# A change to a kernel

A Trainium2 kernel in Tile for eight cores. Each change is traced through the code before it is run; then its result is given, and at the end why.

## The inputs

From the reference program:

~~~python
D_MODEL = 1024
BATCH = 1
SEQ = 256
DEPTH = 2
HEAD_DIM = 64
ROT_DIM = HEAD_DIM // 4
ROPE_THETA = 500000.0
QBLOCK = 128
EPS = 1e-6
MLA_HEADS = 8
MLA_Q_RANK = 256
MLA_KV_RANK = 128
MLA_NOPE = 64
MLA_ROPE = 32
MLA_V = 64
DIL_GROUPS = ((128, 1), (512, 4), (2048, 16))
DIL_HEADS = 4
DSA_HEADS = 8
IDX_HEADS = 8
IDX_DIM = 64
TOPK_MAX = 256
IN_SIZES = (MLA_Q_RANK, MLA_KV_RANK, MLA_ROPE,
            3 * DIL_HEADS * HEAD_DIM, 3 * DIL_HEADS * HEAD_DIM, 3 * DIL_HEADS * HEAD_DIM,
            DSA_HEADS * HEAD_DIM, HEAD_DIM, HEAD_DIM, IDX_HEADS * IDX_DIM, IDX_DIM, IDX_HEADS)
C_IN = sum(IN_SIZES)
N_BRANCH = 3
N_GROUPS = 4
EXPERTS_PER_GROUP = 8
N_EXPERTS = N_GROUPS * EXPERTS_PER_GROUP
TOP_K_SUB = 2
D_EXPERT = 256
kernel_name = "hybrid_mla_dilated_dsa_hmoe_deepnorm"
F32 = jnp.float32
_drawn_inputs = setup_float32
def setup_float32(seed: int = 0) -> dict:
    key = jax.random.key(0)
    ks = jax.random.split(key, 24)
    L, D = DEPTH, D_MODEL
    beta = (8 * DEPTH) ** -0.25
    def nrm(k, shape, scale):
        return jax.random.normal(k, shape, F32) * scale
    return {
        "x": nrm(ks[0], (BATCH, SEQ, D), 1.0),
        "w_in": nrm(ks[1], (L, D, C_IN), D ** -0.5),
        "q_norm_g": 1.0 + nrm(ks[2], (L, MLA_Q_RANK), 0.01),
        "w_uq": nrm(ks[3], (L, MLA_Q_RANK, MLA_HEADS * (MLA_NOPE + MLA_ROPE)), MLA_Q_RANK ** -0.5),
        "kv_norm_g": 1.0 + nrm(ks[4], (L, MLA_KV_RANK), 0.01),
        "w_ukv": nrm(ks[5], (L, MLA_KV_RANK, MLA_HEADS * (MLA_NOPE + MLA_V)), MLA_KV_RANK ** -0.5),
        "w_gate": nrm(ks[6], (L, D, N_BRANCH * D), D ** -0.5),
        "b_gate": nrm(ks[7], (L, N_BRANCH * D), 0.01),
        "w_a": nrm(ks[8], (L, MLA_HEADS * MLA_V, D), beta * (MLA_HEADS * MLA_V) ** -0.5),
        "w_b": nrm(ks[9], (L, DIL_HEADS * HEAD_DIM, D), beta * (DIL_HEADS * HEAD_DIM) ** -0.5),
        "w_c": nrm(ks[10], (L, DSA_HEADS * HEAD_DIM, D), beta * (DSA_HEADS * HEAD_DIM) ** -0.5),
        "w_o": nrm(ks[11], (L, D, D), beta * D ** -0.5),
        "ln1_g": 1.0 + nrm(ks[12], (L, D), 0.01),
        "ln1_b": nrm(ks[13], (L, D), 0.01),
        "w_group": nrm(ks[14], (L, D, N_GROUPS), D ** -0.5),
        "b_group": nrm(ks[15], (L, N_GROUPS), 0.01),
        "w_sub": nrm(ks[16], (L, D, N_EXPERTS), D ** -0.5),
        "b_sub": nrm(ks[17], (L, N_EXPERTS), 0.01),
        "w1": nrm(ks[18], (L, N_EXPERTS, D, D_EXPERT), D ** -0.5),
        "w3": nrm(ks[19], (L, N_EXPERTS, D, D_EXPERT), D ** -0.5),
        "w2": nrm(ks[20], (L, N_EXPERTS, D_EXPERT, D), beta * D_EXPERT ** -0.5),
        "ln2_g": 1.0 + nrm(ks[21], (L, D), 0.01),
        "ln2_b": nrm(ks[22], (L, D), 0.01),
    }
def setup_float32(seed=0):
    import zlib
    import numpy as np
    out = dict(_drawn_inputs(seed))
    spreads = {}
    factors = {'q_norm_g': 8.0,
     'kv_norm_g': 8.0,
     'b_gate': 8.0,
     'ln1_g': 3.029,
     'ln1_b': 2.994,
     'b_group': 7.02,
     'b_sub': 8.0,
     'ln2_g': 3.394,
     'ln2_b': 3.534}
    for name, (base, spread) in spreads.items():
        noise = np.random.default_rng([zlib.crc32(name.encode()), seed]).standard_normal(out[name].shape)
        drawn = base * np.exp(spread * noise) if base else spread * noise
        out[name] = jnp.asarray(drawn.astype(out[name].dtype))
    for name, factor in factors.items():
        out[name] = (out[name] * factor).astype(out[name].dtype)
    return out
def setup_inputs():
    return {k: jnp.asarray(v).astype(jnp.bfloat16) for k, v in setup_float32(0).items()}
~~~

## The kernel

This version passes the check below. Parts that the changes do not touch are left out, as marked.

~~~python
import numpy as np
import ml_dtypes
from concourse import mybir
import concourse.bass as bass
from concourse.expressions import smin, smax
G = [list(range(8))]
AF = mybir.ActivationFunctionType
OP = mybir.AluOpType
AX = mybir.AxisListType
BF = mybir.dt.bfloat16
F16 = mybir.dt.float16
F32 = mybir.dt.float32
ALPHA = 4.0 ** 0.25
NEG = -1.0e30
SENT = -3.0e38
EPS = 1e-6
K = 1024
ORDER = """
J1 M1 J2 P1 J3 M2 J4 M3 P2 M4 P3 J5 M5 T M6 T M7 T M8 P4 K1 T M9 M10 C1 X T T M11 M12 T K2 M13 T T G1 K3 M14 T M15 C2 M16 M17 T M18
D1 S1 T C3 T T M20 T T J22 M19 M21 D2 S2 D3 D4 G2 M22 S3 M23 D5 S4 k2 G3 L M24 M25 D6 S5 k2 S6 M26 D7 M27 D8 M28 S7 k3 B1 S8 B2 B3 k5
"""
DEEP = 1
DPT = 1
WAITS = 8
CORES = ("core_a", "core_b", "hbm")
def input_shard_spec():
    return {
        "w_gate": (None, None, CORES),
        "b_gate": (None, CORES),
        "w1": (None, CORES, None, None),
        "w3": (None, CORES, None, None),
        "w2": (None, CORES, None, None),
    }
def rope_tables():
    t = np.arange(256, dtype=np.float64)
    inv_p = 500000.0 ** (-np.arange(0, 16, 2, dtype=np.float64) / 16)
    inv_m = 500000.0 ** (-np.arange(0, 32, 2, dtype=np.float64) / 32)
    ap = t[:, None] * inv_p[None]
    am = t[:, None] * inv_m[None]
    return np.cos(ap), np.sin(ap), np.cos(am), np.sin(am)
# ... lines 41 to 90 left out
def kernel(tc, ins, outs):
# ... lines 92 to 105 left out
    with es:
# ... lines 107 to 110 left out
        reg = es.enter_context(tc.sbuf_pool(name="reg", bufs=1))
# ... lines 112 to 115 left out
        def ps(name, dt=F32, n=512):
            return psp.tile([128, n], dt, name=name, tag="mm")
        def ps2(name):
            return psa.tile([128, 1024], F32, name=name, tag="acc")
        xn = reg.tile([128, 2, 1024], BF, name="xn", offset=0)
        nc.sync.dma_start(out=xn[:], in_=ins["x"][0].rearrange("(a p) d -> p a d", p=128))
        cc = cst.tile([128, const_np.shape[1]], F16, name="cc")
        nc.sync.dma_start(out=cc[:], in_=d_const[:, :])
        def C(k):
            o, n = off[k]
            return cc[:, o:o + n]
        W = [dict(), dict()]
        R = {}
        chain = []
        touched = {}
        def bulk(o, i):
            d = nc.sync.dma_start(out=o, in_=i)
            if len(chain) > DEEP:
                tc.add_manual_dep(d.ins, chain[-1 - DEEP].ins.name, mybir.DependencyInfo(mybir.DependencyClass.Sync, mybir.DependencyReason.DATA), reason="pacing")
            chain.append(d)
        def touch(dst, src):
            if src is not None and touched.get(id(src), 0) <= DEEP:
                touched[id(src)] = touched.get(id(src), 0) + 1
                nc.gpsimd.tensor_copy(dst, src)
        def load_proj(l, gate=None):
            win = wp2.tile([128, 8, 384], BF, name="win")
            touch(win[0:1, 0, 0:1], gate)
            src = ins["w_in"][l].rearrange("(k p) c -> p k c", p=128)
            bulk(win[:, :, 0:256], src[:, :, bass.ds(qstart, 256)])
            bulk(win[:, :, 256:384], src[:, :, bass.ds(vstart, 128)])
            W[l]["win"] = win
        def load_idx(l, gate=None):
            wx = wp2.tile([128, 8, 712], BF, name="wx")
            touch(wx[0:1, 0, 0:1], gate)
            touch(wx[0:1, 4, 0:1], gate)
            for k in range(0, 8, 4):
                bulk(wx[:, k:k + 4], ins["w_in"][l].rearrange("(k p) c -> p k c", p=128)[:, k:k + 4, 3232:3944])
            W[l].update(wx=wx)
        def prep_idx(l):
            wx = W[l]["wx"]
            wik = wp2.tile([128, 8, 2, 2, 64], BF, name="wik")
            for i, c in ((1, 640), (0, 0)):
                for j in range(2):
                    nc.gpsimd.tensor_copy(wik[:, :, i, j, :], wx[:, :, c:c + 64])
            W[l].update(wik=wik)
            wl = W[l]["wl"]
            nc.gpsimd.tensor_copy(wl[:, :, 416:432], wl[:, :, 400:416])
            nc.gpsimd.tensor_copy(wl[:, :, 432:448], wl[:, :, 384:400])
        def load_gate(l, gate=None):
            wg = wp2.tile([128, 8, 384], BF, name="wg")
            touch(wg[0:1, 0, 0:1], gate)
            bulk(wg[:], ins["w_gate"][l].rearrange("(k p) c -> p k c", p=128))
            W[l].update(wg=wg)
        def load_mla(l, gate=None):
            wl = wp2.tile([128, 8, 448], BF, name="wl")
            touch(wl[0:1, 0, 0:1], gate)
            bulk(wl[:, :, 0:416], ins["w_in"][l].rearrange("(k p) c -> p k c", p=128)[:, :, 0:416])
            W[l].update(wl=wl)
        def load_up(l, gate=None):
            wuq = wp1.tile([128, 2, 768], BF, name="wuq")
            touch(wuq[0:1, 0, 0:1], gate)
            bulk(wuq[:], ins["w_uq"][l].rearrange("(k p) c -> p k c", p=128))
            wukv = wp1.tile([128, 1024], BF, name="wukv")
            touch(wukv[0:1, 0:1], gate)
            bulk(wukv[:], ins["w_ukv"][l])
            W[l].update(wuq=wuq, wukv=wukv)
        def prep_mla(l):
            wl, wuq, wukv = (W[l][n_] for n_ in ("wl", "wuq", "wukv"))
            wkv = wp2.tile([128, 2, 8, 64], BF, name="wkv")
# ... lines 185 to 190 left out
            wkT = wp2.tile([128, 4, 128], BF, name="wkT")
            nc.scalar.copy(wkT[:].rearrange("p m d -> p (m d)"), psX[:, 0:512])
            wqn = wp2.tile([128, 2, 8, 64], BF, name="wqn")
            wqr = wp2.tile([128, 2, 2, 8, 32], BF, name="wqr")
# ... lines 195 to 200 left out
        def load_router(l, gate=None):
            wr = wp2.tile([128, 8, 36], BF, name="wr")
            br = wp2.tile([32, 36], BF, name="br")
            touch(wr[0:1, 0, 0:1], gate)
            touch(wr[0:1, 0, 4:5], gate)
            touch(br[0:1, 0:1], gate)
            touch(br[0:1, 4:5], gate)
            nc.sync.dma_start(out=wr[:, :, 0:4], in_=ins["w_group"][l].rearrange("(k p) c -> p k c", p=128))
            nc.sync.dma_start(out=wr[:, :, 4:36], in_=ins["w_sub"][l].rearrange("(k p) c -> p k c", p=128))
            nc.sync.dma_start(out=br[:, 0:4], in_=ins["b_group"][l:l + 1].to_broadcast([32, 4]))
            nc.sync.dma_start(out=br[:, 4:36], in_=ins["b_sub"][l:l + 1].to_broadcast([32, 32]))
            W[l].update(wr=wr, br=br)
        def load_out(l, gate=None):
            wabc = wp1.tile([128, 10, 1024], BF, name="wabc")
            wo = wp1.tile([128, 8, 1024], BF, name="wo")
            for k, (a, b) in {"w_a": (0, 4), "w_b": (4, 6), "w_c": (6, 10)}.items():
                touch(wabc[0:1, a, 0:1], gate)
                bulk(wabc[:, a:b], ins[k][l].rearrange("(k p) c -> p k c", p=128))
            for h in range(2):
                touch(wo[0:1, 4 * h, 0:1], gate)
                bulk(wo[:, 4 * h:4 * h + 4], ins["w_o"][l, 512 * h:512 * h + 512].rearrange("(k p) c -> p k c", p=128))
            W[l].update(wabc=wabc, wo=wo)
        def load_moe13(l, gate=None):
            w1 = wp1.tile([128, 4, 8, 256], BF, name="w1")
            w3 = wp1.tile([128, 4, 8, 256], BF, name="w3")
            for e in range(4):
                touch(w1[0:1, e, 0, 0:1], gate)
                touch(w3[0:1, e, 0, 0:1], gate)
                bulk(w1[:, e], ins["w1"][l, e].rearrange("(k p) c -> p k c", p=128))
                bulk(w3[:, e], ins["w3"][l, e].rearrange("(k p) c -> p k c", p=128))
            W[l].update(w1=w1, w3=w3)
        def load_moe2(l, gate=None):
            w2 = wp1.tile([128, 4, 2, 1024], BF, name="w2")
            for e in range(4):
                touch(w2[0:1, e, 0, 0:1], gate)
                bulk(w2[:, e], ins["w2"][l, e].rearrange("(k p) c -> p k c", p=128))
            W[l].update(w2=w2)
        identb = cst.tile([128, 128], BF, name="identb")
        nc.vector.tensor_copy(identb[:], C("ident"))
        load_idx(0)
        wz = cst.tile([128, 512], BF, name="wz")
# ... lines 242 to 246 left out
        mk = cst.tile([128, 4, 256], BF, name="mk")
        nc.sync.dma_start(out=mk[:], in_=d_mask[bass.ds(pid128, 128)].rearrange("p (a t) -> p a t", a=4))
        eye = cst.tile([128, 128], F32, name="eye")
        nc.sync.dma_start(out=eye[:], in_=d_eye[:, :])
        load_router(0)
        vb = cst.tile([128, 128], BF, name="vb")
# ... lines 253 to 258 left out
        onesD = cst.tile([128, 3, 128], F32, name="onesD")
# ... lines 260 to 262 left out
        ones32 = cst.tile([32, 128], F16, name="ones32")
        nc.vector.memset(ones32[:], 1.0)
        QBd = cst.tile([128, 3, 256], F16, name="QBd")
        QBc = cst.tile([128, 2, 128], F16, name="QBc")
        QBi = cst.tile([128, 2, 128], F16, name="QBi")
        QBq = cst.tile([128, 2, 4, 2, 32], F16, name="QBq")
        slots = cst.tile([128, 256], F16, name="slots")
        nc.gpsimd.iota(slots[:], [[1, 256]], base=1, channel_multiplier=0, allow_small_or_imprecise_dtypes=True)
        p97 = cst.tile([32, 1], F32, name="p97")
        nc.gpsimd.iota(p97[:], [[0, 1]], base=97, channel_multiplier=1, allow_small_or_imprecise_dtypes=True)
        place = cst.tile([32, 2, 224], F16, name="place")
        nc.vector.tensor_scalar(place[:, 0], slots[0:32, 0:224], p97[:], None, OP.is_equal)
        nc.vector.tensor_scalar(place[:, 1], slots[0:32, 0:224], p97[:], None, OP.is_ge)
        c3 = cst.tile([32, 8, 8], F16, name="c3")
        nc.vector.memset(c3[:], 0.0)
        rep = cst.tile([64, 128], F32, name="rep")
# ... lines 279 to 281 left out
        xg = act.tile([128, 8, 256], F16, name="xg")
# ... lines 283 to 287 left out
        x16 = act.tile([128, 8, 32], F16, name="x16")
        nc.vector.tensor_copy(x16[:], xg[:, :, bass.ds(pid32, 32)])
        ax = act.tile([128, 8, 32], F32, name="ax")
# ... lines 291 to 293 left out
        pv = cst.tile([128, 128], F32, name="pv")
        nc.vector.tensor_copy(pv[:], vps[:, 0:128])
        hb = cst.tile([128, 6], F32, name="hb")
        nc.vector.tensor_scalar(hb[:], pv[:, 64:70], 0.5, None, OP.mult)
        def bcast(o, i, how, pat):
            with tc.collective(replica_groups=G, shared_outs=[o], sems=1) as c:
                inc = c.remote_dma_broadcast_einops(o, i, remote_sem=c.sems[0], **{how: pat})
                c.wait_inc(c.sems[0], inc, acquire=[o])
        def gather_x(x16):
            xg_ = act.tile([128, 8, 256], F16, name="xg")
            bcast(xg_[:].rearrange("p t (r c) -> p t r c", r=8), x16[:], "repeat", "R p t c -> S p t R c")
            return xg_
        I32 = mybir.dt.int32
        def newton(v, n, name, R_):
            y = tmp.tile([128, n], F32, name="rsy" + name)
            t = tmp.tile([128, n], F32, name="rst" + name)
# ... lines 310 to 319 left out
        def rsqrt(v, n, name):
            for _ in newton(v, n, name, R):
                pass
            return R["rs" + name]
        def layer_norm(rr, goff, boff, l, after):
            nc.scalar.activation(rr[:, 1], rr[:, 0], AF.Square)
            red = tmp.tile([128, 2, 32], F32, name="red")
# ... lines 327 to 332 left out
            mu = tmp.tile([128, 32], F32, name="mu")
            nc.vector.tensor_copy(mu[:], sp_[:, 0:32])
            msq = tmp.tile([128, 32], F32, name="msq")
            nc.vector.tensor_mul(msq[:], mu[:], mu[:])
            var = tmp.tile([128, 32], F32, name="var")
            nc.vector.scalar_tensor_tensor(var[:], sp_[:, 32:64], EPS, msq[:], OP.add, OP.subtract)
            rstd = rsqrt(var[:], 32, "l")
            xc = reg.tile([128, 8, 32], F32, name="xc", offset=25 * K)
# ... lines 341 to 344 left out
            x16 = act.tile([128, 8, 32], F16, name="x16")
            nc.vector.tensor_add(x16[:], xc[:], bb)
            xo = act.tile([128, 8, 32], F32, name="xo")
            nc.vector.tensor_add(xo[:], xc[:], bb)
            ax_ = act.tile([128, 8, 32], F32, name="ax")
            nc.scalar.mul(ax_[:], xo[:], ALPHA)
            return x16, xo, ax_
        def softmax2(psS, name, out, dt=F16):
            nm = tmp.tile([128, 2], F32, name="nm" + name)
            nc.vector.tensor_reduce(nm[:], psS, AX.X, OP.max, negate=True)
            yield
            P = reg.tile([128, 2, 256], dt, name="P" + name, offset=20 * K if name == "a" else 24 * K)
            sm = tmp.tile([128, 2], F32, name="sm" + name)
# ... lines 358 to 360 left out
            rs = tmp.tile([128, 2], F32, name="rs" + name)
# ... lines 362 to 366 left out
        def transposed(P, name, dt=F16):
            psT = ps("psT" + name, dt, 512)
            idn = C("ident") if dt == F16 else eye[:]
            for q in range(2):
                for k in range(2):
                    nc.tensor.transpose(psT[:, (2 * q + k) * 128:(2 * q + k + 1) * 128], P[:, q, k * 128:(k + 1) * 128], idn)
            PT = reg.tile([128, 2, 2, 128], dt, name="PT" + name, offset=22 * K if name == "a" else 25 * K)
            nc.scalar.copy(PT[:].rearrange("p q k c -> p (q k c)"), psT[:, 0:512])
            return PT
        warm = psw.tile([128, 512], F32, name="warm")
        def keep(n):
            for _ in range(n):
                nc.tensor.matmul(warm[:], lhsT=identb[:], rhs=wz[:], start=True, stop=True)
        own = bass.ds(pid32, 32)
        hs = [slice(0, 64), slice(64, 128)]
        def input_proj(l, xg, x16):
            win = W[l]["win"]
            P4 = act.tile([128, 512], F16, name="P4")
# ... lines 385 to 388 left out
            A16 = reg.tile([128, 512], F16, name="A16", offset=16 * K)
# ... lines 390 to 395 left out
            V4 = act.tile([128, 2, 128], F16, name="V4")
            nc.scalar.copy(V4[:].rearrange("p k d -> p (k d)"), pv_[:, 0:256])
            VA = reg.tile([128, 8, 2, 128], F16, name="VA", offset=8 * K)
# ... lines 399 to 401 left out
            tt1 = reg.tile([128, 512], F16, name="tt1", offset=17 * K)
            tt2 = reg.tile([128, 512], F16, name="tt2", offset=20 * K)
# ... lines 404 to 409 left out
            PA = reg.tile([128, 8, 2, 256], F16, name="PA", offset=0)
# ... lines 411 to 415 left out
        def sparse_key(l, xg):
# ... lines 417 to 420 left out
            K16 = reg.tile([128, 256], F16, name="K16", offset=21 * K)
# ... lines 422 to 426 left out
            K1 = reg.tile([128, 256], F16, name="K1", offset=21 * K + 512)
            K2 = reg.tile([128, 256], F16, name="K2", offset=27 * K + 512)
# ... lines 429 to 431 left out
            ckd = tmp.tile([128, 256], F16, name="ckd")
# ... lines 433 to 435 left out
        def gates(l, xg):
            wg = W[l]["wg"]
            Gs = act.tile([128, 8, 3, 32], F32, name="Gs")
# ... lines 439 to 447 left out
            GT = act.tile([128, 8, 3, 32], F32, name="GT")
# ... lines 449 to 451 left out
        def indexer(l, xg, x16):
# ... lines 453 to 463 left out
            J16 = tmp.tile([128, 384], F16, name="J16")
            nc.scalar.copy(J16[:], psJ[:, 0:384])
            iw8 = tmp.tile([8, 32], F16, name="iw8")
# ... lines 467 to 471 left out
            J1 = reg.tile([128, 384], F16, name="J1", offset=22 * K)
            J2 = reg.tile([128, 384], F16, name="J2", offset=23 * K)
# ... lines 474 to 477 left out
            ik = tmp.tile([128, 256], F16, name="ik")
# ... lines 479 to 486 left out
            rel = reg.tile([128, 2, 256], F32, name="rel", offset=24 * K)
# ... lines 488 to 492 left out
            iW = tmp.tile([128, 2, 128], F32, name="iW")
# ... lines 494 to 500 left out
            sc = tmp.tile([128, 256], F32, name="sc")
            nc.vector.tensor_add(sc[:], psS[:, 0:256], mk[:, 0])
            m8 = tmp.tile([128, 8], F32, name="m8")
# ... lines 504 to 509 left out
            sb = tmp.tile([128, 256], BF, name="sb")
# ... lines 511 to 513 left out
        def split(psO, o0, n, OH):
            v = psO[:, 0:n * 64].rearrange("p (m b c) -> p m b c", b=2, c=32)
            for h in range(2):
                nc.scalar.copy(OH[hs[h], o0:o0 + n, 0], v[hs[h], :, h, :])
            yield
            for h in range(2):
                nc.vector.tensor_sub(OH[hs[h], o0:o0 + n, 1], v[hs[h], :, h, :], OH[hs[h], o0:o0 + n, 0])
            yield
        def mla_rope_key(l, xg):
# ... lines 523 to 527 left out
            kr2 = reg.tile([64, 256], F32, name="kr2", offset=13 * K + 256)
# ... lines 529 to 532 left out
            kr = reg.tile([128, 256], F32, name="kr", offset=14 * K + 256)
# ... lines 534 to 536 left out
        def mla(l, xg, x16, OH):
# ... lines 538 to 544 left out
            lat = reg.tile([128, 320], F32, name="lat", offset=12 * K)
            nc.scalar.copy(lat[:], psN[:, 0:320])
            sq = reg.tile([128, 320], F32, name="sq", offset=26 * K)
# ... lines 548 to 554 left out
            vk = tmp.tile([128, 34], F32, name="vk")
# ... lines 556 to 560 left out
            nq = reg.tile([128, 64], F32, name="nq", offset=15 * K + 256)
# ... lines 562 to 564 left out
            nh = tmp.tile([128, 2, 64], F16, name="nh")
# ... lines 566 to 573 left out
            ck = tmp.tile([128, 256], F32, name="ck")
# ... lines 575 to 578 left out
            def qmm(o, w):
                n = 0
                for k in range(2):
                    for j in range(2):
                        nc.tensor.matmul(o, lhsT=w[:, k].rearrange("p h d -> p (h d)"), rhs=nh[:, j, 32 * k:32 * k + 32], start=(n == 0), stop=(n == 3))
                        n += 1
# ... lines 585 to 596 left out
            q1 = tmp.tile([128, 2, 2, 32], F32, name="q1")
# ... lines 598 to 601 left out
            QR = reg.tile([128, 2, 4, 32], F32, name="QR", offset=18 * K)
# ... lines 603 to 610 left out
            QA = reg.tile([128, 256], F32, name="QA", offset=19 * K)
# ... lines 612 to 624 left out
            ckT = tmp.tile([128, 2, 128], F32, name="ckT")
# ... lines 626 to 634 left out
            ol = tmp.tile([128, 2, 256], F16, name="ol")
            nc.scalar.copy(ol[:, 0], psOl[:, 0:256])
            yield
            nc.vector.tensor_sub(ol[:, 1], psOl[:, 0:256], ol[:, 0])
            yield
            psOa = ps("psOa")
            for m in range(4):
                for j in range(2):
                    nc.tensor.matmul(psOa[:, m * 64:(m + 1) * 64], lhsT=wkv[:, 1, 2 * m:2 * m + 2].rearrange("p h d -> p (h d)"),
                                     rhs=ol[:, j, m * 64:(m + 1) * 64], start=(j == 0), stop=(j == 1))
            yield from split(psOa, 0, 4, OH)
        def dilated(OH):
            pa, VA = R["pa"], R["VA"]
            dq = pa[:, 0:12].rearrange("p (g s) t -> p g s t", g=3)
            for h in range(2):
                nc.scalar.mul(QBd[hs[h]].rearrange("p g (b c) -> p g b c", c=32)[:, :, h::6, :], dq[hs[h], :, 0:2, own], 0.125)
            yield
            psD = ps2("psD")
            for g in range(3):
                o = psD[:, g * 256:(g + 1) * 256]
                nc.tensor.matmul(o, lhsT=identb[:], rhs=mk[:, 1 + g], start=True, stop=False)
                nc.tensor.matmul(o, lhsT=QBd[:, g, 0:128], rhs=pa[:, 4 * g + 2], start=False, stop=False)
                nc.tensor.matmul(o, lhsT=QBd[:, g, 128:256], rhs=pa[:, 4 * g + 3], start=False, stop=True)
            yield
            nmd = tmp.tile([128, 1], F32, name="nmd")
            nc.vector.tensor_reduce(nmd[:], psD[:, 0:768], AX.X, OP.max, negate=True)
            yield
            Pd = reg.tile([128, 768], F16, name="Pd", offset=27 * K + 512)
            smd = tmp.tile([128, 1], F32, name="smd")
            nc.scalar.activation(Pd[:], psD[:, 0:768], AF.Exp, bias=nmd[:], accum_out=smd[:])
            yield
            rsd = tmp.tile([128, 1], F32, name="rsd")
            nc.vector.reciprocal(rsd[:], smd[:])
            nc.vector.tensor_scalar(Pd[:], Pd[:], rsd[:], None, OP.mult)
            yield
            psTd = ps("psTd", F16, 1024)
            for j in range(6):
                nc.tensor.transpose(psTd[:, j * 128:(j + 1) * 128], Pd[:, j * 128:(j + 1) * 128], C("ident"))
            PTd = reg.tile([128, 6, 128], F16, name="PTd", offset=29 * K)
            (nc.vector.tensor_copy if DPT else nc.scalar.copy)(PTd[:].rearrange("p j c -> p (j c)"), psTd[:, 0:768])
            yield
            psOd = ps("psOd")
            for m in range(2):
                for j in range(6):
                    nc.tensor.matmul(psOd[:, m * 64:(m + 1) * 64], lhsT=VA[:, 2 * (j // 2) + m, j % 2],
                                     rhs=PTd[:, j, m * 64:(m + 1) * 64], start=(j == 0), stop=(j == 5))
            yield from split(psOd, 4, 2, OH)
        def sparse(OH):
            pa = R["pa"]
            for h in range(2):
                nc.scalar.mul(QBc[hs[h]].rearrange("p q (m b c) -> p (q m) b c", m=2, b=2)[:, :, h, :], pa[hs[h], 12:16, own], 0.125)
            vs = tmp.tile([128, 2, 2, 64], F16, name="vs")
            nc.gpsimd.tensor_copy(vs[:], R["VA"][:, 6, :, 64:128].unsqueeze(2).to_broadcast([128, 2, 2, 64]))
            yield
            ckd = R["ckd"]
            psC = ps("psC")
            for q in range(2):
                o = psC[:, q * 256:(q + 1) * 256]
                nc.tensor.matmul(o, lhsT=identb[:], rhs=mk[:, 0], start=True, stop=False)
                nc.tensor.matmul(o, lhsT=QBc[:, q], rhs=ckd[:], start=False, stop=False)
                nc.tensor.matmul(o, lhsT=identb[:], rhs=R["sb"][:], start=False, stop=True)
            yield
            yield from softmax2(psC[:].rearrange("p (q t) -> p q t", q=2), "c", R)
            PTc = transposed(R["c"], "c")
            yield
            psOc = ps("psOc")
            for q in range(2):
                for k in range(2):
                    nc.tensor.matmul(psOc[:, q * 128:(q + 1) * 128], lhsT=vs[:, k].rearrange("p a d -> p (a d)"), rhs=PTc[:, q, k], start=(k == 0), stop=(k == 1))
            yield from split(psOc, 6, 4, OH)
        def branches(l, OH):
            wabc = W[l]["wabc"]
            kt = [(0, 4), (4, 6), (6, 10)]
            m3 = reg.tile([128, 3, 256], F32, name="m3", offset=16 * K)
            R["m3"] = m3
            g = R["GT"][:].rearrange("p r i c -> p (r i) c")
            for n, b in enumerate((1, 0, 2)):
                psB = ps("psB%d" % b)
                for j in range(2):
                    for t in range(8):
                        for kk in range(*kt[b]):
                            nc.tensor.matmul(psB[:, t * 32:(t + 1) * 32], lhsT=wabc[:, kk, t * 128:(t + 1) * 128],
                                             rhs=OH[:, kk, j], start=(t == 0 and kk == kt[b][0] and j == 0), stop=(t == 7 and kk == kt[b][1] - 1 and j == 1))
                nc.vector.scalar_tensor_tensor(m3[:, n].rearrange("p (t c) -> p t c", t=8), g[:, 8 * b:8 * b + 8], 1.0,
                                               psB[:, 0:256].rearrange("p (t c) -> p t c", t=8), OP.add, OP.mult)
                if n:
                    nc.vector.tensor_add(m3[:, 0], m3[:, 0], m3[:, n])
                yield
        PE = mybir.EngineType.PE
        with tc.manual_schedule(engines={PE}):
            for l in range(2):
                prep_idx(l)
                OH = act.tile([128, 10, 2, 32], F16, name="OH")
                gens = dict(P=input_proj(l, xg, x16), J=indexer(l, xg, x16), M=mla(l, xg, x16, OH), G=gates(l, xg),
                            C=sparse_key(l, xg), K=mla_rope_key(l, xg), D=dilated(OH), S=sparse(OH), B=branches(l, OH))
                def loads():
                    load_out(l, R["pa0"])
                    load_moe13(l, R["pa0"])
                with tc.manual_schedule(engines={PE, mybir.EngineType.Activation, mybir.EngineType.DVE}):
                    for step in ORDER.split():
                        if step == "L":
                            loads()
                        elif step == "X":
                            prep_mla(l)
                        elif step[0] == "k":
                            keep(int(step[1:]))
                        else:
                            next(gens["J" if step == "T" else step[0]], None)
                    for k_, g_ in gens.items():
                        assert next(g_, "end") == "end", k_
                wr32 = wp2.tile([128, 8, 36], F32, name="wr32")
                nc.gpsimd.tensor_copy(wr32[:], W[l]["wr"][:])
                wo, m3 = W[l]["wo"], R["m3"]
                mT = reg.tile([128, 8, 2, 32], F16, name="mT", offset=19 * K)
                m_ = m3[:, 0].rearrange("p (t c) -> p t c", t=8)
                nc.scalar.copy(mT[:, :, 0, :], m_)
                nc.vector.tensor_sub(mT[:, :, 1, :], m_, mT[:, :, 0, :])
                psM = ps("psM")
                for j in range(2):
                    for t in range(8):
                        for k in range(8):
                            nc.tensor.matmul(psM[:, t * 32:(t + 1) * 32], lhsT=wo[:, k, t * 128:(t + 1) * 128], rhs=mT[:, k, j],
                                             start=(t == 0 and k == 0 and j == 0), stop=(t == 7 and k == 7 and j == 1))
                rr = reg.tile([128, 2, 8, 32], F32, name="rr", offset=23 * K)
                nc.vector.scalar_tensor_tensor(rr[:, 0], psM[:, 0:256].rearrange("p (t c) -> p t c", t=8), 0.5, ax[:], OP.mult, OP.add)
                x16, xo, ax = layer_norm(rr, 0, 16, l, 16)
                xg = gather_x(x16)
                wr, br = wr32, W[l]["br"]
                psL = ps("psL")
                for k in range(8):
                    nc.tensor.matmul(psL[0:32, 0:36], lhsT=xo[:, k], rhs=wr[:, k], start=(k == 0), stop=(k == 7))
                lg = tmp.tile([32, 36], F32, name="lg")
                nc.vector.tensor_add(lg[:], psL[0:32, 0:36], br[:])
                gm = tmp.tile([32, 1], F32, name="gm")
                nc.vector.tensor_reduce(gm[:], lg[:, 0:4], AX.X, OP.max)
                gd = tmp.tile([32, 4], F32, name="gd")
                nc.vector.tensor_scalar(gd[:], lg[:, 0:4], gm[:], None, OP.subtract)
                ss = tmp.tile([32, 4, 16], F16, name="ss")
                nc.vector.tensor_scalar(ss[:], gd[:].unsqueeze(2).to_broadcast([32, 4, 16]), 0.0, None, OP.is_ge)
                selr = tmp.tile([32, 8, 8], F16, name="selr")
                bcast(selr[:], ss[:].rearrange("p g (h f) -> p (g h) f", h=2), "rearrange", "R p S f -> S p R f")
                xtok = reg.tile([128, 2, 1024], F16, name="xtok", offset=0)
                for a in range(2):
                    psXt = ps("psXt", F16, 1024)
                    for t in range(8):
                        nc.tensor.transpose(psXt[:, t * 128:(t + 1) * 128], xg[:, t, a * 128:(a + 1) * 128], C("ident"))
                    (nc.vector.tensor_copy if a else nc.scalar.copy)(xtok[:, a], psXt[:])
                load_moe2(l, selr[0:1, 0, 0:1])
                if l == 0:
                    load_idx(1)
                    load_mla(1)
                    load_proj(1)
                keep(WAITS)
                psP = ps("psP")
                sr = selr[:].rearrange("p (a q) f -> p q a f", a=2)
                for j in range(2):
                    for q in range(4):
                        nc.tensor.matmul(psP[:, 2 * j:2 * j + 2], lhsT=place[:, j, 96 - 32 * q:224 - 32 * q], rhs=sr[:, q, :, 0], start=(q == 0), stop=(q == 3))
                for q in range(4):
                    nc.tensor.matmul(psP[:, 4:6], lhsT=ones32[:], rhs=sr[:, q, :, 0], start=(q == 0), stop=(q == 3))
                tp = tmp.tile([128, 6], F32, name="tp")
                nc.vector.tensor_copy(tp[:], psP[:, 0:6])
                nc.vector.tensor_add(tp[:, 3:4], tp[:, 3:4], tp[:, 4:5])
                many = tmp.tile([1, 1], mybir.dt.int32, name="many")
                nc.vector.tensor_add(many[:], tp[0:1, 4:5], tp[0:1, 5:6])
                w1, w3, w2 = W[l]["w1"], W[l]["w3"], W[l]["w2"]
                cwt = tmp.tile([32, 8, 8], F16, name="cwt")
                Y = [reg.tile([128, 8, 4, 32], F16, name="Y%d" % y, offset=(4 + 2 * y) * K) for y in range(2)]
                def weights():
                    gn = tmp.tile([32, 4], F32, name="gn")
                    nc.vector.tensor_scalar(gn[:], gd[:], 0.0, NEG, OP.is_lt, OP.mult)
                    sub = tmp.tile([32, 32], F32, name="sub")
                    nc.vector.tensor_add(sub[:].rearrange("p (g e) -> p g e", g=4), lg[:, 4:36].rearrange("p (g e) -> p g e", g=4),
                                         gn[:].unsqueeze(2).to_broadcast([32, 4, 8]))
                    ge = tmp.tile([32, 4], F32, name="ge")
                    gs = tmp.tile([32, 1], F32, name="gs")
                    nc.scalar.activation(ge[:], gd[:], AF.Exp, accum_out=gs[:])
                    s8 = tmp.tile([32, 8], F32, name="s8")
                    nc.vector.max(s8[:], sub[:])
                    dv = tmp.tile([32, 1], F32, name="dv")
                    nc.vector.tensor_sub(dv[:], s8[:, 0:1], s8[:, 1:2])
                    gp = tmp.tile([32, 1], F32, name="gp")
                    nc.vector.reciprocal(gp[:], gs[:])
                    th = tmp.tile([32, 1], F32, name="th")
                    nc.scalar.activation(th[:], dv[:], AF.Tanh, scale=0.5)
                    wt = tmp.tile([32, 2], F32, name="wt")
                    nc.vector.tensor_scalar(wt[:, 0:1], th[:], 0.25, 0.25, OP.mult, OP.add)
                    nc.vector.tensor_scalar(wt[:, 1:2], th[:], -0.25, 0.25, OP.mult, OP.add)
                    nc.vector.tensor_scalar(wt[:], wt[:], gp[:], None, OP.mult)
                    c1 = tmp.tile([32, 32], F32, name="c1")
                    nc.vector.tensor_scalar(c1[:], sub[:], s8[:, 0:1], wt[:, 0:1], OP.is_equal, OP.mult)
                    c2 = tmp.tile([32, 32], F32, name="c2")
                    nc.vector.tensor_scalar(c2[:], sub[:], s8[:, 1:2], wt[:, 1:2], OP.is_equal, OP.mult)
                    nc.vector.tensor_add(c3[:, :, 0:4], c1[:].rearrange("p (s e) -> p s e", s=8), c2[:].rearrange("p (s e) -> p s e", s=8))
                    bcast(cwt[:], c3[:], "rearrange", "R p S f -> S p R f")
                def token_weights():
                    psV = ps("psV")
                    cv = cwt[:].rearrange("p (a q) f -> p q a f", a=2)
                    for q in range(4):
                        nc.tensor.matmul(psV[:, 0:8].rearrange("p (a e) -> p a e", a=2), lhsT=place[:, 0, 96 - 32 * q:224 - 32 * q], rhs=cv[:, q, :, 0:4], start=(q == 0), stop=(q == 3))
                    cw = tmp.tile([128, 8], F16, name="cw")
                    nc.vector.tensor_copy(cw[:], psV[:, 0:8])
                    return cw
                def moe(n, cw):
                    S = reg.tile([128, 2, 128], F16, name="S", offset=22 * K + 512)
                    for a in range(2):
                        nc.vector.tensor_scalar(S[:, a], slots[:, 128 * n:128 * n + 128], tp[:, 2 + a:3 + a], tp[:, a:a + 1], OP.is_equal, OP.mult)
                    xs = reg.tile([128, 8, 128], F16, name="xs", offset=4 * K)
                    for b in range(2):
                        psX2 = ps("psX2")
                        for t in range(4):
                            for a in range(2):
                                c0 = (4 * b + t) * 128
                                nc.tensor.matmul(psX2[:, t * 128:(t + 1) * 128], lhsT=xtok[:, a, c0:c0 + 128], rhs=S[:, a], start=(a == 0), stop=(a == 1))
                        (nc.vector.tensor_copy if b else nc.scalar.copy)(xs[:, 4 * b:4 * b + 4].rearrange("p t c -> p (t c)"), psX2[:])
                    if not n:
                        weights()
                    psS_ = ps("psST", F16, 512)
                    for a in range(2):
                        nc.tensor.transpose(psS_[:, a * 128:(a + 1) * 128], S[:, a], C("ident"))
                    ST = reg.tile([128, 256], F16, name="ST", offset=22 * K)
                    nc.scalar.copy(ST[:], psS_[:, 0:256])
                    hT = reg.tile([128, 4, 2, 128], F16, name="hT", offset=16 * K)
                    py = ps2("py")
                    cs = reg.tile([128, 4, 128], F16, name="cs", offset=12 * K)
                    def up(e):
                        ph = ps("ph")
                        for j, w in enumerate((w1, w3)):
                            for f in range(2):
                                for k in range(8):
                                    nc.tensor.matmul(ph[:, (2 * j + f) * 128:(2 * j + f + 1) * 128],
                                                     lhsT=w[:, e, k, f * 128:(f + 1) * 128], rhs=xs[:, k], start=(k == 0), stop=(k == 7))
                        tha = reg.tile([128, 256], F16, name="tha", offset=26 * K + 512 * (e % 2))
                        nc.scalar.activation(tha[:], ph[:, 0:256], AF.Tanh, scale=0.5)
                        u = reg.tile([128, 256], F32, name="u", offset=27 * K + 1024 * (e % 2))
                        nc.vector.scalar_tensor_tensor(u[:], tha[:], 1.0, ph[:, 0:256], OP.add, OP.mult)
                        return u, ph
                    def scale(e, u, ph, cw):
                        v = reg.tile([128, 2, 128], F32, name="v", offset=14 * K + 1024 * (e % 2))
                        nc.vector.tensor_mul(v[:], ph[:, 256:512].rearrange("p (f c) -> p f c", f=2), cs[:, e].unsqueeze(1).to_broadcast([128, 2, 128]))
                        nc.vector.tensor_mul(hT[:, e].rearrange("p f c -> p (f c)"), u[:], v[:].rearrange("p f c -> p (f c)"))
                    def down(e, b):
                        for f in range(2):
                            nc.tensor.matmul(py[:, 512 * b:512 * b + 512], lhsT=hT[:, e, f], rhs=w2[:, e, f, 512 * b:512 * b + 512],
                                             start=(e == 0 and f == 0), stop=(e == 3 and f == 1))
                    h0 = up(0)
                    if not n:
                        cw = token_weights()
                    psC_ = ps("psCs")
                    for e in range(4):
                        for a in range(2):
                            nc.tensor.matmul(psC_[:, e * 128:(e + 1) * 128], lhsT=cw[:, 4 * a + e:4 * a + e + 1].to_broadcast([128, 128]), rhs=S[:, a], start=(a == 0), stop=(a == 1))
                    nc.scalar.copy(cs[:].rearrange("p e c -> p (e c)"), psC_[:])
                    scale(0, *h0, cw)
                    for e in range(1, 4):
                        h = up(e)
                        scale(e, *h, cw)
                        for b in range(2):
                            down(e - 1, b)
                    for b in range(2):
                        down(3, b)
                    y16 = reg.tile([128, 1024], F16, name="y16", offset=18 * K)
                    for b in range(2):
                        (nc.vector.tensor_copy if b else nc.scalar.copy)(y16[:, 512 * b:512 * b + 512], py[:, 512 * b:512 * b + 512])
                    for y in range(2):
                        for t2 in range(2):
                            po = ps("po")
                            for t in range(2):
                                c0 = (4 * y + 2 * t2 + t) * 128
                                nc.tensor.matmul(po[:, t * 256:(t + 1) * 256], lhsT=y16[:, c0:c0 + 128], rhs=ST[:], start=True, stop=True)
                            o = Y[y][:, :, 2 * t2:2 * t2 + 2, :].rearrange("p s t c -> p t s c")
                            i_ = po[:].rearrange("p (t s c) -> p t s c", t=2, s=8)
                            if n:
                                nc.vector.tensor_add(o, o, i_)
                            else:
                                (nc.vector.tensor_copy if t2 else nc.scalar.copy)(o, i_)
                    return cw
                cw = moe(0, None)
                YR = []
                for y in range(2):
                    yr = reg.tile([128, 8, 128], F16, name="YR%d" % y, offset=(8 + 2 * y) * K)
                    bcast(yr[:], Y[y][:].rearrange("p s t c -> p s (t c)"), "rearrange", "R p S f -> S p R f")
                    YR.append(yr)
                keep(8)
                psF = ps("psF")
                for y in range(2):
                    for r in range(8):
                        nc.tensor.matmul(psF[:, y * 128:(y + 1) * 128], lhsT=C("ident"), rhs=YR[y][:, r], start=(r == 0), stop=(r == 7))
                rr = reg.tile([128, 2, 8, 32], F32, name="rr", offset=23 * K)
                nc.vector.tensor_add(rr[:, 0], psF[:, 0:256].rearrange("p (t c) -> p t c", t=8), ax[:])
                x16, xo, ax = layer_norm(rr, 32, 48, l, 22 if l == 0 else 16)
                if l == 0:
                    xg = gather_x(x16)
                    g0 = xg[0:1, 0, 0:1]
                    load_up(1, g0)
                    load_gate(1, g0)
                    load_router(1, g0)
        psZ = [ps("psZ%d" % h) for h in range(2)]
        for t in range(8):
            nc.tensor.transpose(psZ[t // 4][0:32, (t % 4) * 128:(t % 4 + 1) * 128], xo[:, t], eye[:])
        ob = act.tile([32, 1024], BF, name="ob")
        for h in range(2):
            (nc.vector.tensor_copy if h else nc.scalar.copy)(ob[:, h * 512:(h + 1) * 512], psZ[h][0:32, :])
        OB = reg.tile([32, 8, 1024], BF, name="OB", offset=0)
        bcast(OB[:], ob[:], "repeat", "R p f -> S p R f")
        nc.sync.dma_start(out=out[0].rearrange("(r p) d -> p r d", p=32), in_=OB[:])
~~~

## The check

Each version is built for the chip and then run in the instruction-level simulator with its race detector on. The run must end, and the outputs must be finite and agree with the reference within bounds. A version can fail by a data race, a semaphore race, a deadlock, NaN or inf, wrong values, a read of memory that it has not written, or a refusal by the build. The simulator fills memory that was never written with NaN and refuses most reads of bytes that still belong to an earlier tile. Tile gives a tile its slot at its first write; tiles of one tag take their slots in the order in which the code first writes them, while other ready work may be reordered; a deadlock over slots is found when the kernel is built.

## Change 1, to the kernel above

~~~diff
--- before.py
+++ after.py
@@ -910,6 +910,9 @@
                                 (nc.vector.tensor_copy if t2 else nc.scalar.copy)(o, i_)
                     return cw
                 cw = moe(0, None)
+                count = nc.values_load(many[:], engines=[PE, mybir.EngineType.Activation, mybir.EngineType.DVE], min_val=0, max_val=256)
+                with tc.If(count > 128):
+                    moe(1, cw)
                 YR = []
                 for y in range(2):
                     yr = reg.tile([128, 8, 128], F16, name="YR%d" % y, offset=(8 + 2 * y) * K)
~~~

### Trace

1. The diff has one hunk with two parts.
   - `nc.values_load(many[:], engines=[PE, Activation, DVE], ...)` reads the [1,1] int32 tile `many` into registers of three engines.
   - `with tc.If(count > 128): moe(1, cw)` traces a second body. It touches `reg` tiles `S`, `xs`, `ST`, `hT`, `cs`, `tha`, `u`, `v`, `y16`, PSUM tags "mm" and "acc", and reads `xtok`, `tp`, `cw`, `slots`, `w1`, `w3`, `w2`, and `Y[0]`, `Y[1]` for an in-place add. It is traced once per layer.

2. Who writes `many`? `nc.vector.tensor_add(many[:], tp[0:1, 4:5], tp[0:1, 5:6])` writes it before `moe(0, None)`. Columns 4 and 5 come from the `ones32` matmuls, which sum the 0/1 selections of each 128-token half. Column 4 is only read by the `tp[:, 3:4]` update, so it is intact. The sum is an integer from 0 to 256, exact in fp32 and within `min_val`/`max_val`. This question closes on the `tensor_add` line.

3. Do the three engines cover the guarded body? Its matmuls and transposes are PE, its copies and Tanh are Activation, and its `tensor_scalar`, `tensor_mul` and `tensor_add` are DVE. `if not n: weights()` skips the only broadcast, and `if not n: cw = token_weights()` keeps the passed `cw`. No GpSimd or DMA instruction is inside, so the condition exists on each engine used.

4. Are the indices legal for n=1? `slots[:, 128 * n:128 * n + 128]` is columns 128 to 255 of a 256-wide tile, holding 129 to 256. `tp[:, 2 + a:3 + a]` stays in columns 2 and 3. `S` is [128,2,128]. These close.

5. PSUM: `py` is a [128,1024] fp32 tile, two banks. The py of pass 0 is last read by the two `y16` copies, before pass 1 writes its own. Every accumulation starts with `start=True`. Tags "mm" and "acc" rotate through tiles whose readers precede the new writes. Nothing is held across passes in PSUM.

6. Byte ranges in `reg`, with K = 1024:
   - `xtok`: 2*1024*2 = 4096 B, 0 to 4K.
   - `Y0`: 8*4*32*2 = 2048 B, 4K to 6K. `Y1`: 6K to 8K.
   - `xs`: 8*128*2 = 2048 B, `offset=4 * K`, 4K to 6K.
   - `cs` 12K to 13K, `v` 14K to 16K, `hT` 16K to 18K, `y16` 18K to 20K, `ST` 22K to 22.5K, `S` 22.5K to 23K, `tha` 26K to 27K, `u` 27K to 29K.

   `xs` and `Y0` cover exactly the same bytes.

7. Is that overlap harmless in pass 0? `Y` is created before `moe`, but takes its place at its first write, `o` for n=0 near the end. By then `up(3)` has read `xs` for the last time. The order is `xs(0)` written, read, released, then `Y0` written. This holds, and explains why a single pass can share the range.

8. Does it stay harmless with pass 1? The traced order is:
   - `Y0` first written in pass 0, po copies with `y=0`.
   - `xs(1)` first written by the copies out of `psX2`, at 4K to 6K.
   - `xs(1)` read by `up(0)` to `up(3)`, leading to `hT`, `py`, `y16`, `po`.
   - `nc.vector.tensor_add(o, o, i_)` reads and writes `Y0`.
   - `bcast(yr[:], Y[y]...)` reads `Y0`.

   `Y0` is released only after all its accessors, and the last two come after `xs(1)`. The first write of `xs(1)` needs the 4K to 6K bytes free. It therefore waits for the release of `Y0`. That release waits for the `tensor_add`, which needs `po`, `y16`, `py`, `hT` and finally `xs(1)`. The cycle closes on itself.

9. Could the branch being untaken save it? Each group expects about 64 of 256 tokens, so `count > 128` is probably false at run time. However, slot assignment happens for the traced instructions when the kernel is built, and the `If` body is scheduled whatever the count. The cycle exists in both layers, first in layer 0. Reordering does not help, because slots are taken in the order in which the code first writes the tiles, `Y0` before `xs(1)`, and the other edges are data dependences or the release rule.

10. Other `reg` ranges of pass 1: `cs`, `v`, `hT`, `y16`, `ST`, `S`, `tha` and `u` meet only their own pass 0 versions, whose readers are finished. `xtok` at 0 to 4K stays live and untouched. `YR0` at 8K is first written after the block. No second overlap of live tiles appears.

11. The lines left out do not decide this, since all tiles in the cycle are printed. If the builder let fixed offsets clobber each other instead, the untaken branch would leave the values correct; that is the remaining path to a pass. The forecast is a deadlock over the 4K to 6K range found at build: `xs` of the second pass waits for `Y0`, and `Y0` waits for the second pass.

Verdict before the run: it deadlocks (chance of passing: 10 in 100).

### Result

The version deadlocked.

~~~text
concourse.bass_interp.DeadlockException: Deadlock detected!
Tile xs_1493 (needed by I-1503, InstTensorCopy from kernel.py::849) is waiting for a slot of tag 'offset=4096 bytes=2048 bufs=1 align_bytes=32' of pool 'reg' (bufs=1); all of that tag's slots are held by Y0_1203.
If the tiles on a line above must be live at the same time, raise bufs= for their tag or give some of them another tag.
If tiles on the same bytes must be live at the same time, give one of them other bytes, for example with offset= or a larger ring window.
Core 0, ins I-1523, InstMatmult from kernel.py::865 deadlocked waiting for instruction I-1503, InstTensorCopy from kernel.py::849 to complete in instruction I-1523
Core 0, ins I-1524, InstMatmult from kernel.py::865 deadlocked waiting for instruction I-1503, InstTensorCopy from kernel.py::849 to complete in instruction I-1524
Core 0, ins I-1524, InstMatmult from kernel.py::865 deadlocked waiting for instruction I-1523, InstMatmult from kernel.py::865 to start in instruction I-1524
Core 0, ins I-1525, InstMatmult from kernel.py::865 deadlocked waiting for instruction I-1524, InstMatmult from kernel.py::865 to start in instruction I-1525
Core 0, ins I-1528, InstMatmult from kernel.py::865 deadlocked waiting for instruction I-1513, Ins
~~~

## Trying a fix

Step 8 found this: `xs_1493` is the second pass's `xs`, first written by the `InstTensorCopy` I-1503, and `Y0_1203` holds its 2048 bytes at 4096. `xs` needs bytes apart from `Y`; 20K to 22K lie unused between `y16` and `ST`. The message is cut.

~~~diff
--- before.py
+++ after.py
@@ -840,5 +840,5 @@
                     for a in range(2):
                         nc.vector.tensor_scalar(S[:, a], slots[:, 128 * n:128 * n + 128], tp[:, 2 + a:3 + a], tp[:, a:a + 1], OP.is_equal, OP.mult)
-                    xs = reg.tile([128, 8, 128], F16, name="xs", offset=4 * K)
+                    xs = reg.tile([128, 8, 128], F16, name="xs", offset=20 * K)
                     for b in range(2):
                         psX2 = ps("psX2")
~~~

At 20K, `xs` ends where `ST` starts and meets only attention tiles such as `tt2`, `K16` and the softmax tile, finished before the experts start. The second `xs` then waits only for the first, whose readers are done, so `Y0` can stay live through the add. The pool already reaches past 30K, so it does not grow. A second fault in the load of `many` or in the `If` remains possible, since the deadlock hid it. Chance of passing: 82 in 100.

The patched version passed the check.

The pass confirms that the build now orders both expert passes with the count load and the `If` intact; the patched version was not run on a chip. The patch cures the fault: `xs` and `Y0` no longer share bytes, and nothing of the change is given up. No output shown tells whether `count` exceeded 128, so correct values from an executed second pass are not shown.

## Why change 1 failed

The deciding rule is that a tile placed by offset keeps its bytes until its last access, and an overlapping tile written later in program order waits for that. The message's waiting tile and holder show the rule at work. Here the last accesses to `Y0`, the adds of pass 1 and the broadcast, come after the second `xs` and the adds need its results, so the wait cannot end. Before the change only pass 0 ran: the last `up(3)` read of `xs` came before the first write of `Y0`, so the bytes passed on once and were not needed back until the broadcast had read `Y0`.

On a chip. The build stops while the instructions are being ordered, so no program exists and nothing reaches a chip.

The trace in hindsight. Step 8 decided it, resting on the sizes and offsets in step 6, and it holds. Step 7 rightly gives why one pass could share the range.

Step 9 took it that the build orders the `If` body whatever the count, and the result bears this out. Its estimate of about 64 tokens per group carried nothing. The path to a pass in step 11, that fixed offsets might overwrite each other, is refuted by the message.

The patched version supports steps 2 to 5 and 10 as far as the check goes, since it keeps the count load, the `If` and the rest of pass 1 unchanged. Step 3 is wrong in placing all the copies on Activation: with `nc.vector.tensor_copy if b`, one of the two copies into `xs` and one of the two into `y16` run on DVE. Its conclusion stands, because DVE is also in the `engines` list.

To carry over. When a change runs a body a second time, in a pool with fixed offsets, list the tiles that the first run leaves live and compare their bytes with every tile the body writes before their last use, be it in the body or after it. An `If` around the second run does not remove that slot demand.
